# A change to a kernel

A Trainium2 kernel in Tile. Each change is traced through the code before it is run; then its result is given, and at the end why.

## The reference

~~~python
import math
import jax, jax.numpy as jnp
from jax import lax
import numpy as np
D_MODEL = 1024
BATCH = 1
SEQ = 1024
DEPTH = 1
CHUNK = 64
D_MIX = D_MODEL
POOL_W = D_MIX // 2
POOL_WINDOWS = (2, 4, 8, 16)
N_POOL = len(POOL_WINDOWS)
POOL_GROUP = POOL_W // N_POOL
ATT_W = D_MIX - POOL_W
N_HEADS = 8
HEAD_DIM = ATT_W // N_HEADS
LEFT_CHUNKS = 8
BAND = (LEFT_CHUNKS + 1) * CHUNK
MAX_REL = 128
N_REL = 2 * MAX_REL + 1
D_FF = 2816
CONV_K = 3
PLE_DIM = 256
IN_COLS = POOL_W + 3 * ATT_W
EPS = 1e-6
kernel_name = "hybrid_pool_chunkattn_convffn_ple"
def rmsnorm(x, g):
    xf = x.astype(jnp.float32)
    y = xf * lax.rsqrt(jnp.mean(xf * xf, axis=-1, keepdims=True) + EPS)
    return (y * g.astype(jnp.float32)).astype(x.dtype)
def pool_mixer(u, w, b, scale):
    B, S, _ = u.shape
    ug = u.reshape(B, S, N_POOL, POOL_GROUP).astype(jnp.float32)
    cs = jnp.cumsum(ug, axis=1)
    cs = jnp.concatenate([jnp.zeros_like(cs[:, :1]), cs], axis=1)
    t = jnp.arange(S)
    pooled = []
    for gi, win in enumerate(POOL_WINDOWS):
        start = jnp.maximum(t + 1 - win, 0)
        cnt = (t + 1 - start).astype(jnp.float32)
        s = cs[:, t + 1, gi] - cs[:, start, gi]
        pooled.append(s / cnt[None, :, None])
    y = (jnp.stack(pooled, axis=2) - ug).astype(u.dtype)
    y = jnp.einsum('bsgc,gcd->bsgd', y, w) + b.reshape(N_POOL, POOL_GROUP)
    return y.reshape(B, S, POOL_W) * scale
def _rel_index():
    i = np.arange(CHUNK)[:, None]
    j = np.arange(BAND)[None, :]
    dist = i + LEFT_CHUNKS * CHUNK - j
    return (np.clip(dist, -MAX_REL, MAX_REL) + MAX_REL).astype(np.int32)
def chunk_attention(q, k, v, rel_bias):
    B, S, H, Dh = q.shape
    nc = S // CHUNK
    pad = LEFT_CHUNKS * CHUNK
    kp = jnp.pad(k, ((0, 0), (pad, 0), (0, 0), (0, 0)))
    vp = jnp.pad(v, ((0, 0), (pad, 0), (0, 0), (0, 0)))
    bias = rel_bias.astype(jnp.float32)[:, _rel_index()]
    qc = q.reshape(B, nc, CHUNK, H, Dh).transpose(1, 0, 2, 3, 4)
    scale = 1.0 / math.sqrt(Dh)
    band_pos = jnp.arange(BAND)
    def one_chunk(args):
        c, qb = args
        kb = lax.dynamic_slice_in_dim(kp, c * CHUNK, BAND, axis=1)
        vb = lax.dynamic_slice_in_dim(vp, c * CHUNK, BAND, axis=1)
        s = jnp.einsum('bqhd,bkhd->bhqk', qb, kb).astype(jnp.float32) * scale + bias
        valid = band_pos + c * CHUNK >= pad
        s = jnp.where(valid[None, None, None, :], s, -jnp.inf)
        pr = jax.nn.softmax(s, axis=-1).astype(vb.dtype)
        return jnp.einsum('bhqk,bkhd->bqhd', pr, vb)
    out = lax.map(one_chunk, (jnp.arange(nc), qc))
    return out.transpose(1, 0, 2, 3, 4).reshape(B, S, H * Dh)
def causal_dwconv(h, w, b):
    S = h.shape[1]
    hp = jnp.pad(h, ((0, 0), (CONV_K - 1, 0), (0, 0)))
    y = hp[:, 0:S] * w[0]
    for kk in range(1, CONV_K):
        y = y + hp[:, kk:kk + S] * w[kk]
    return y + b
def setup_inputs(seed: int = 0) -> dict:
    key = jax.random.key(seed)
    ks = jax.random.split(key, 20)
    f32 = jnp.float32
    nrm = lambda k, shape, s: (jax.random.normal(k, shape, f32) * s).astype(f32)
    return {
        "x": nrm(ks[0], (BATCH, SEQ, D_MODEL), 1.0),
        "p": nrm(ks[1], (DEPTH, BATCH, SEQ, PLE_DIM), 1.0),
        "norm_mix_g": 1.0 + nrm(ks[2], (DEPTH, D_MODEL), 0.02),
        "w_in": nrm(ks[3], (DEPTH, D_MODEL, IN_COLS), D_MODEL ** -0.5),
        "pool_w": nrm(ks[4], (DEPTH, N_POOL, POOL_GROUP, POOL_GROUP), POOL_GROUP ** -0.5),
        "pool_b": nrm(ks[5], (DEPTH, POOL_W), 0.01),
        "pool_scale": 1.0 + nrm(ks[6], (DEPTH, POOL_W), 0.1),
        "rel_bias": nrm(ks[7], (DEPTH, N_HEADS, N_REL), 0.5),
        "w_out": nrm(ks[8], (DEPTH, D_MIX, D_MODEL), 0.5 * D_MIX ** -0.5),
        "norm_ffn_g": 1.0 + nrm(ks[9], (DEPTH, D_MODEL), 0.02),
        "w_up": nrm(ks[10], (DEPTH, D_MODEL, 2 * D_FF), D_MODEL ** -0.5),
        "conv_w": nrm(ks[11], (DEPTH, CONV_K, D_FF), CONV_K ** -0.5),
        "conv_b": nrm(ks[12], (DEPTH, D_FF), 0.01),
        "w_down": nrm(ks[13], (DEPTH, D_FF, D_MODEL), 0.5 * D_FF ** -0.5),
        "norm_ple_g": 1.0 + nrm(ks[14], (DEPTH, D_MODEL), 0.02),
        "w_ple_gate": nrm(ks[15], (DEPTH, D_MODEL, D_MODEL), D_MODEL ** -0.5),
        "b_ple_gate": nrm(ks[16], (DEPTH, D_MODEL), 0.01),
        "w_ple": nrm(ks[17], (DEPTH, PLE_DIM, D_MODEL), 0.5 * PLE_DIM ** -0.5),
        "final_g": 1.0 + nrm(ks[18], (D_MODEL,), 0.02),
    }
def reference(x, p, norm_mix_g, w_in, pool_w, pool_b, pool_scale, rel_bias, w_out,
              norm_ffn_g, w_up, conv_w, conv_b, w_down, norm_ple_g, w_ple_gate,
              b_ple_gate, w_ple, final_g):
    B, S, _ = x.shape
    h = x
    for i in range(DEPTH):
        hn = rmsnorm(h, norm_mix_g[i])
        z = hn @ w_in[i]
        u = z[..., :POOL_W]
        q, k, v = jnp.split(z[..., POOL_W:], 3, axis=-1)
        q = q.reshape(B, S, N_HEADS, HEAD_DIM)
        k = k.reshape(B, S, N_HEADS, HEAD_DIM)
        v = v.reshape(B, S, N_HEADS, HEAD_DIM)
        a = pool_mixer(u, pool_w[i], pool_b[i], pool_scale[i])
        o = chunk_attention(q, k, v, rel_bias[i])
        h = h + jnp.concatenate([a, o], axis=-1) @ w_out[i]
        hn = rmsnorm(h, norm_ffn_g[i])
        up = hn @ w_up[i]
        gt, val = up[..., :D_FF], up[..., D_FF:]
        gt = causal_dwconv(gt, conv_w[i], conv_b[i])
        h = h + (jax.nn.gelu(gt, approximate=False) * val) @ w_down[i]
        hn = rmsnorm(h, norm_ple_g[i])
        gate = jax.nn.sigmoid(hn @ w_ple_gate[i] + b_ple_gate[i])
        h = h + gate * (p[i] @ w_ple[i])
    return rmsnorm(h, final_g)
_drawn_inputs = setup_inputs
def setup_inputs(seed=0):
    import zlib
    import numpy as np
    out = dict(_drawn_inputs(seed))
    spreads = {}
    factors = {'norm_mix_g': 8.0,
     'pool_b': 42.288,
     'rel_bias': 3.711,
     'norm_ffn_g': 6.795,
     'conv_b': 39.396,
     'norm_ple_g': 64.0,
     'b_ple_gate': 64.0,
     'final_g': 8.423,
     'p': 2.801,
     'w_ple_gate': 4.211,
     'w_ple': 2.81}
    for name, (base, spread) in spreads.items():
        noise = np.random.default_rng([zlib.crc32(name.encode()), seed]).standard_normal(out[name].shape)
        drawn = base * np.exp(spread * noise) if base else spread * noise
        out[name] = __import__('jax').numpy.asarray(drawn.astype(out[name].dtype))
    for name, factor in factors.items():
        out[name] = (out[name] * factor).astype(out[name].dtype)
    return out
~~~

## The kernel

This version passes the check below. Parts that the changes do not touch are left out, as marked.

~~~python
import numpy as np
import concourse.bass as bass
import concourse.tile as tile
from concourse import mybir
F32 = mybir.dt.float32
F32R = mybir.dt.float32r
AF = mybir.ActivationFunctionType
ALU = mybir.AluOpType
P = 128
SEQ = 1024
D = 1024
KT = D // P
NTOK = SEQ // P
N_HEADS = 8
HD = 64
# ... lines 16 to 28 left out
C_PS = C_PB + 4
C_GF = C_PS + 4
C_GP = C_GF + KT
C_BG = C_GP + KT
C_GL = C_BG + KT
# ... lines 34 to 55 left out
AHEAD = 60
UNITS = [(c, ts) for c in range(N_HEADS // 2) for ts in [(0, 1)] + [(t,) for t in range(2, NTOK)]]
NU = len(UNITS)
PER = NU // (N_HEADS // 2)
# ... lines 60 to 66 left out
def block_at(k, t):
    t0, t1 = group_at(t)
    return t1 * t + k if t0 == 0 else 5 * (t - t0) + k - t + 4 - max(0, 4 - t0)
def trunk(tc, xT, pT, vecs, w_qk0, w_in, w_v, bias, counts, pool_w, w_out, w_up, w_down,
          w_gate, w_ple, out):
    nc = tc.nc
    act, dve, pe, pool, sp = nc.scalar, nc.vector, nc.tensor, nc.gpsimd, nc.sync
    with tc.tile_pool(name="sb", bufs=1) as sb, \
            tc.tile_pool(name="ps", bufs=1, space=bass.MemoryType.PSUM) as pp, \
# ... lines 76 to 92 stand in the diff
            return ap.bitcast(F32)
        def mm3(ps, ahi, alo, bhi, blo, first, last, more=False):
            pe.matmul(ps, ahi, bhi, start=first, stop=False, skip_group_check=more)
            pe.matmul(ps, ahi, blo, start=False, stop=False, skip_group_check=more)
            pe.matmul(ps, alo, bhi, start=False, stop=last, skip_group_check=more)
        def split(src, hi, lo, pinned=False):
            both = (act.activation(hi, src, AF.Copy),
                    dve.tensor_tensor(lo, src, rv(hi), ALU.subtract))
            if pinned:
                for i in both:
                    tc.keep_in_program_order(i)
        mhalf = small[:, 0:1]
        pool.memset(mhalf, -0.5)
        pool.memset(ident, 0.0)
        pool.affine_select(out=ident, in_=ident, compare_op=ALU.not_equal, fill=1.0, base=0,
                           pattern=[[-1, P]], channel_multiplier=1)
        act.activation(small[:, 1:2], mhalf, AF.Exp)
# ... lines 110 to 119 stand in the diff
                 + [r(120 + 4 * s + 2 * y, 512).rearrange("p (k c) -> p k c", k=4) for y in range(2)] for s in range(3)]
        PT = [r(132 + 14 * y, 3584).rearrange("p (b x q) -> p b x q", x=2, q=P) for y in range(2)]
        raw = [f(4 * s, 1024) for s in range(2)]
        rstd_bc = f(8, 1024)
        biasb = [f(b, 640) for b in (12, 14.5, 57.875)]
        Sb = [f(b, 640) for b in (17, 19.5)]
        o32 = f(22, 4096).rearrange("p (h t) -> p h t", h=4)
        qk32 = [f(38 + 4 * s, 1024) for s in range(2)]
# ... lines 128 to 138 left out
        def load(src, n=1024):
            t = raw[rawn[0] % 2][:, 0:n]
            rawn[0] += 1
            sp.dma_start(t, src)
# ... lines 143 to 147 left out
        def v_mm(t, k, ps, wv):
            ts_ = slice((t % 4) * P, (t % 4 + 1) * P)
            mm3(ps, XTH[t // 4][:, k, ts_], XTL[t // 4][:, k, ts_], wv[0][:, k], wv[1][:, k],
# ... lines 151 to 153 left out
        def start_mm(k):
            for h in range(2):
                for c in range(2):
                    mm3(PS[:, 2 * c + h], w0h[:, k, c * P:(c + 1) * P], w0l[:, k, c * P:(c + 1) * P],
                        XTH[h][:, k], XTL[h][:, k], k == 0, k == KT - 1)
# ... lines 159 to 163 left out
        dve.memset(rv(warm), 0.0)
# ... lines 165 to 167 left out
        def squared(k):
            act.activation(xraw[k], xraw[k], AF.Square)
            if k:
                dve.tensor_tensor(xraw[0], xraw[0], xraw[k], ALU.add)
        for k in range(KT):
            xs = xraw[k]
            for h in range(2):
                sp.dma_start(xs[:, h * 512:(h + 1) * 512], xT[k, :, h * 512:(h + 1) * 512])
                if k == 0 and h == 0:
                    act.dma_start(vec, vecs)
                if k % 2 and h:
                    sp.dma_start(wvraw[k // 2], w_v[0, :, (k - 1) * 256:(k + 1) * 256])
                if (k, h) in blocks:
                    ka, ke = blocks[k, h]
                    sp.dma_start(wq[:, ka:ke], w_qk0[:, ka * 256:ke * 256].rearrange("p (k c) -> p k c", c=256))
            g = vec[:, C_GMIX + k:C_GMIX + k + 1]
            for h in range(2):
                xk = xs[:, h * 512:(h + 1) * 512]
                act.activation(XTH[h][:, k], xk, AF.Copy, scale=g)
                dve.scalar_tensor_tensor(XTL[h][:, k], xk, g, rv(XTH[h][:, k]), ALU.mult, ALU.subtract)
                if h == 0:
                    split(wq[:, k], w0h[:, k], w0l[:, k])
            if k % 2:
                wv = wvraw[k // 2].rearrange("p (k c) -> p k c", k=2)
                split(wv, wv1[0][:, k - 1:k + 1], wv1[1][:, k - 1:k + 1])
# ... lines 193 to 199 left out
        sp.dma_start(cnt, counts)
        for t in range(NTOK):
            pe.matmul(PS[:, 7, t:t + 1], xraw[0][:, t * P:(t + 1) * P], ones, start=True, stop=True)
        dve.tensor_scalar(rstd_tok, PS[:, 7, 0:NTOK], 1.0 / D, EPS, ALU.mult, ALU.add)
        pool.tensor_tensor(rstd_tok, rstd_tok, mhalf.to_broadcast([P, NTOK]), ALU.pow)
        start_mm(KT - 1)
        start_v(KT - 1)
        def v_outs(t, half, ps):
# ... lines 208 to 214 stand in the diff
            for fn in v_outs(t, half, ps):
                fn()
        def qk_out(c, h, ps):
            hs = slice(h * 512, (h + 1) * 512)
            dve.tensor_tensor(qk32[c][:, hs], ps, rstd_bc[:, hs], ALU.mult)
        laid = set()
        pending, now, owed = [], [0.0], set()
        def push(t, *fns):
            for n, fn in enumerate(fns):
                pending.append((t + 0.8 * n, len(pending), fn))
        def flush():
# ... lines 226 to 228 left out
            for _, _, fn in todo:
                fn()
        def lay(c, x, h):
            z = slice(h * 512, (h + 1) * 512)
            def last(fn):
                fn()
                laid.add((c, x, h))
            src = qk32[x][:, z]
            if x:
                hi, lo = [a[:, z] for a in K[c % 2]]
                return [lambda: act.activation(hi, src, AF.Copy),
                        lambda: last(lambda: dve.tensor_tensor(lo, src, rv(hi), ALU.subtract))]
            hi, lo = [a[:, z] for a in Q]
            return [lambda: act.activation(hi, src, AF.Copy, scale=-0.125),
                    lambda: last(lambda: dve.scalar_tensor_tensor(lo, src, -0.125, rv(hi), ALU.mult, ALU.subtract))]
        later, tail = [], []
        def run_later(n):
            for fn in later[:n]:
                fn()
            del later[:n]
        def rstd_rows(h):
# ... lines 250 to 252 left out
            act.activation(rstd_bc[:, h * 512:(h + 1) * 512], PS[:, 7], AF.Copy)
# ... lines 254 to 260 left out
        for t in range(VT0, NTOK):
# ... lines 262 to 269 left out
        def load_bias(h):
            b = biasb[h % 3]
            sp.dma_start(b, bias[h])
            def turned():
# ... lines 274 to 277 left out
        def softmax(todo, valued):
            for i, (x, b, ps, S, s_) in enumerate(todo):
# ... lines 280 to 287 left out
                def scaled(x=x, S=S, s_=s_):
                    if x:
                        act.activation(S, S, AF.Copy, scale=s_[:, 2:3])
                    else:
                        dve.tensor_scalar(S, S, s_[:, 2:3], None, ALU.mult)
# ... lines 293 to 298 left out
        def scores(u):
            c, ts = UNITS[u]
            Kh, Kl = K[c % 2]
            todo = []
            for z, t in enumerate(ts):
# ... lines 304 to 313 left out
                for x in range(2):
                    p0 = places[x][0]
                    ps = PS[:, p0:p0 + 3:2, 0:wide] if nk > 3 else PS[:, p0, 0:n]
# ... lines 317 to 319 left out
        def probs_t(u):
            c, ts = UNITS[u]
            total = key_tiles(u)
            def place(x, m):
                n = 2 * m + x
                return (2, HD * n) if n < 8 else (6, 384 + HD * (n - 8))
            for x in range(2):
                for m in range(total):
                    bank, col = place(x, m)
                    for y in range(2):
                        pe.transpose(PS[:, bank + y, col:col + HD], Sb[x][halves[y], m * P:(m + 1) * P],
                                     ident[halves[y], halves[y]], tile_position=(HD * y, 0))
            todo, m = [], 0
            for t in ts:
                nk = min(t + 1, BANDT)
                b0 = block_at(t + 1 - nk, t)
                for a, b in ((0, min(nk, 4)), (4, nk)):
                    if b > a:
                        bank, col = place(0, m + a)
                        todo.append((b0 + a, b0 + b, bank, PS[:, bank:bank + 2, col:col + 2 * HD * (b - a)]))
                m += nk
            return todo
        def probs_out(todo, valued):
            for a, b, bank, ps in todo:
                src = ps.rearrange("p a (n q) -> p n a q", q=HD)
                hi, lo = [pt[:, a:b].rearrange("p k x (a q) -> p (k x) a q", a=2) for pt in PT]
                far = bank > 3
                push(3.5 if far else 0.0, lambda hi=hi, src=src: act.activation(hi, src, AF.Copy))
                push((3.55 if valued else 4.4) if far else 2.5 if valued else 3.7,
                     lambda lo=lo, src=src, hi=hi: dve.tensor_tensor(lo, src, rv(hi), ALU.subtract))
        credit, turns, valued = 0.0, [], [False]
        def values(u):
            nonlocal credit
            c_, ts = UNITS[u]
            if not is_last(u):
                return
            t0, t1 = group_at(ts[-1])
            n, by = t1 - t0, 4 if t0 else t1
            while c_ >= 2 and len(v_ready) < t1 or u < NU - 1 and at[0] < 2.3:
# ... lines 359 to 362 left out
            reach = {k: (max(t0, k), min(t1, k + BANDT)) for k in range(max(0, t0 - 4), t1)}
            wide = [k for k, (a, b) in reach.items() if b - a == n]
# ... lines 365 to 367 left out
            free = (bankn[0] + 1) % 2
            if n == 2:
                bank = free if u < NU - 1 else 5
                Os = [PS[:, bank, 256 * j:256 * j + 256] for j in range(2)]
            else:
                Os = [PS[:, bank, 0:n * P] for bank in (5, free)]
            todo = [(part, k) for part in range(2) for k in keys]
            for j in range(2):
# ... lines 376 to 382 stand in the diff
            for j in range(2):
                a = halves[j]
                dve.tensor_tensor(o32[a, c_, t0 * P:t1 * P], Os[j][a], otmp[a, 0:n * P], ALU.add)
        nw = [0]
        bankn = [0]
        at = [0]
        blocks_, ready = [8 + 1, 4 + 1, 8 + 2, 4 + 2, 8 + 3, None, 4 + 3, 2, 3, 0, 1], {}
        wvr, wv2, there = [], [], set()
        def slot(last=None):
            if last is not None:
                assert unit_at[0] >= NU - 1
                return [None] + [r((142, 156)[last] + 2 * y, 512).rearrange("p (k c) -> p k c", k=4) for y in range(2)]
            nw[0] += 1
            return wring[(nw[0] - 1) % 3]
        def split_later(parts, soon=False):
            t = now[0] - 0.3 if soon else max(5.2, now[0] + 0.4)
            for i, (name, src, hi, lo) in enumerate(parts):
                def low(name=name, src=src, hi=hi, lo=lo):
                    (pool if name[0] in (4 + 1, 8 + 2, 4 + 2, 8 + 3, 2) else dve).tensor_tensor(lo, src, rv(hi), ALU.subtract)
                    there.add(name)
                push(t + 0.7 * i * (not soon), lambda src=src, hi=hi: act.activation(hi, src, AF.Copy))
                push(t + (0.25 + 0.02 * i if soon else 0.8 + 0.7 * i), low)
        def v_weights(z):
            wv2.append([w[0] for w in (slot(), slot())] if z == 0 else [slot()[0], r(156, 1024).rearrange("p (k c) -> p k c", k=4)])
            split_later([(("v", z, k), wvr[z][:, k], wv2[z][0][:, k], wv2[z][1][:, k])
                         for k in (slice(0, 2), slice(2, 4))], z == 1)
        def v_load(z):
            wvr.append(load(w_v[1, :, z * 1024:(z + 1) * 1024]).rearrange("p (k c) -> p k c", k=4))
        def weights(ct, half):
            if (ct, half) in ready:
                return
            if half == 0:
                raws_[ct] = load(w_in[ct]).rearrange("p (k c) -> p k c", k=KT)
            _, hi, lo = slot(half if ct == blocks_[-1] else None)
            ready[ct, half] = hi, lo
            split_later([((ct, half), raws_[ct][:, 4 * half:4 * half + 4], hi, lo)], ct == 4 + 3)
        raws_ = {}
        def project(ct, evac, wait=None):
# ... lines 421 to 423 left out
            behind = blocks_[blocks_.index(ct) + 1] if ct != blocks_[-1] else ""
            for h in range(2):
                bankn[0] += 1
                bank = bankn[0] % 2
                if bank in owed:
                    flush()
                for k in range(KT):
# ... lines 431 to 434 left out
                    hi, lo = ready[ct, k // 4]
                    mm3(PS[:, bank], hi[:, k % 4], lo[:, k % 4], XTH[h][:, k], XTL[h][:, k], k == 0, k == KT - 1)
                    if (h, k) == ((1, 0) if behind == blocks_[-1] else (0, 2)) and behind != "":
                        v_load(0) if behind is None else weights(behind, 0)
# ... lines 439 to 444 left out
                if wait:
                    while not all((wait[0], x, h) in laid for x in wait[1]):
# ... lines 447 to 449 left out
        def project_v():
# ... lines 451 to 453 left out
            for t0 in range(0, NTOK, 2):
                bankn[0] += 1
                bank = bankn[0] % 2
# ... lines 457 to 461 left out
                for i, (t, z) in enumerate(order):
                    ps = PS[:, bank, 256 * (t % 2):256 * (t % 2) + 256]
# ... lines 464 to 473 left out
                for z in range(2):
                    t = t0 + z
                    hi, lo = v_outs(t, 1, PS[:, bank, 256 * z:256 * z + 256])
# ... lines 477 to 487 left out
        def project_u(g):
            def evac(h, ps):
                hs = slice(h * 512, (h + 1) * 512)
# ... lines 491 to 496 left out
            eng, queue = (pool, later) if g != 1 else (dve, tail)
# ... lines 498 to 521 left out
        def mix(g, between=None):
            yh, yl = ya[g]
            a32 = a32s[g % 2]
            for h in range(2):
                hs = slice(h * 512, (h + 1) * 512)
                ps = PS[:, 6 + h]
                gs = slice(g * P, (g + 1) * P)
                mm3(ps, pwh[:, gs], pwl[:, gs], yh[:, hs], yl[:, hs], True, True)
                act.activation(a32[:, hs], ps, AF.Identity, bias=pbs[:, g:g + 1],
                               scale=vec[:, C_PS + g:C_PS + g + 1])
            if between:
                between()
            for h in range(2):
                hs = slice(h * 512, (h + 1) * 512)
# ... lines 536 to 575 left out
        def unit(u):
# ... lines 577 to 579 left out
            if u < NU:
                c, ts = UNITS[u]
# ... lines 582 to 654 left out
        HS = [slice(0, 512), slice(512, 1024)]
        H = [f(8 + 4 * d, 1024) for d in range(KT)]
# ... lines 657 to 661 left out
        class Norm:
            def __init__(self, ts, acc, sq, ssq_bank, out_bank, whole=True):
                self.whole = whole
                self.ts, self.acc, self.sq, self.n = ts, acc, sq, 0
                self.nt = (ts.stop - ts.start) // P
                z = nst[0]
                self.ssq = PS[:, ssq_bank, 4 * z:4 * z + self.nt]
                self.out = PS[:, out_bank, 0:self.nt * P]
                self.s = stat[z % len(stat)][:, 0:self.nt]
                nst[0] += 1
            def add(self, d, eng=dve):
                src = H[d][:, self.ts]
                self.q = self.sq[self.n % len(self.sq)]
                if self.n == 0:
                    act.activation(self.acc, src, AF.Square)
                else:
                    act.activation(self.q, src, AF.Square)
                    if self.n < KT - 1 or self.whole:
                        eng.tensor_tensor(self.acc, self.acc, self.q, ALU.add)
                self.n += 1
            def sums(self):
                for t in range(self.nt):
                    ts_ = slice(t * P, (t + 1) * P)
                    pe.matmul(self.ssq[:, t:t + 1], self.acc[:, ts_], ones, start=True, stop=self.whole)
                    if not self.whole:
                        pe.matmul(self.ssq[:, t:t + 1], self.q[:, ts_], ones, start=False, stop=True)
                dve.tensor_scalar(self.s, self.ssq, 1.0 / D, EPS, ALU.mult, ALU.add)
                pool.tensor_tensor(self.s, self.s, mhalf.to_broadcast([P, self.nt]), ALU.pow)
            def rows(self, dst=None):
                for t in range(self.nt):
                    pe.transpose(self.out[:, t * P:(t + 1) * P], self.s[:, t:t + 1].to_broadcast([P, P]), ident)
                if dst is not None:
                    act.activation(dst, self.out, AF.Copy)
# ... lines 695 to 697 left out
        norm_a = Norm(HS[0], tmp[0], tmp[2:3], 6, 6)
        norm_b = Norm(HS[1], tmp[1], tmp[3:4], 6, 6, False)
# ... lines 700 to 704 left out
        v_pool = tc.tile_pool(name="v", bufs=1)
        V = v_pool.__enter__().tile([P, SEQ], F32, name="V")
# ... lines 707 to 743 left out
        def summed(to, a, b, op=ALU.add):
# ... lines 745 to 775 left out
        def product(bank, first):
            i = done[0]
            prepare(i + 1)
            form = forms[order[i][1]]
# ... lines 780 to 786 left out
        b11, b21, b12, b22 = hn[0][0:4], hn[0][4:8], hn[1][0:4], hn[1][4:8]
# ... lines 788 to 820 left out
        def keep(dst, bank, scale=1.0):
            with tc.high_priority(AHEAD):
                act.activation(dst, PS[:, bank], AF.Copy, scale=scale)
        def seed(to, bank, scale=1.0):
# ... lines 825 to 868 left out
        def values_in(ts, negative=None):
# ... lines 870 to 883 left out
        def store(dst, ts=slice(0, SEQ)):
# ... lines 885 to 898 left out
        def down_mm(d, h, bank, ws, gs):
            for i in range(2):
                w_, a = ws[i], gs[i]
                mm3(PS[:, bank], w_[0][:, d * P:(d + 1) * P], w_[1][:, d * P:(d + 1) * P],
                    a[:, h * 512:(h + 1) * 512], a[:, 1024 + h * 512:1024 + (h + 1) * 512], i == 0, i == 1)
        def down_add(d, h, bank):
            dve.tensor_tensor(H[d][:, HS[h]], H[d][:, HS[h]], PS[:, bank], ALU.add)
# ... lines 906 to 931 left out
        split_done, asked = set(), set()
# ... lines 933 to 947 left out
        def ask():
            if not raws:
                return
            for side in "wa":
                for kind in ("one", "grow"):
                    queue = todo_of[side, kind]
                    while queue:
# ... lines 955 to 961 left out
                        grown = parts(side, g, n)[1]
# ... lines 963 to 981 left out
        def split_next(pinned=False):
# ... lines 983 to 993 left out
            for side in "wa":
                sign = -1.0 if side == "a" and n in NEGATIVE else 1.0
                for j in range(2):
                    t = raws[side, buffer(side, n), j]
                    hi, lo = pairs[side, j]
# ... lines 999 to 1007 left out
        def down_next():
# ... lines 1009 to 1012 left out
            for d in range(4):
                for j in range(2):
                    (whi, wlo), (ahi, alo) = pairs["w", j], pairs["a", j]
                    ds_ = slice(d * P, (d + 1) * P)
                    mm3(PS[:, 4 + d], whi[:, ds_], wlo[:, ds_], ahi, alo, fresh and j == 0, j == 1, not fresh)
                to, h = {1: (4, 1), 5: (4, 1), 6: (4, 1), 7: (4, 1), 2: (0, 0), 4: (4, 0), 3: (0, 1)}[n]
# ... lines 1019 to 1023 left out
        def downs(fi, at):
            return {n: [down_next] for i, n in enumerate(steps[fi]) if i in at}
        for fi in range(4):
            up(fi, negative(fi))
            if fi == 0:
                b_pool = tc.tile_pool(name="bq", bufs=1)
                bp = b_pool.__enter__()
# ... lines 1031 to 1033 left out
                for s, side in enumerate("wa"):
                    for j in range(2):
                        p_ = spots[2 * s + j]
                        pairs[side, j] = p_[:, 0:512], p_[:, 512:1024]
                        for q, kind in enumerate(("one", "grow")):
# ... lines 1039 to 1042 left out
            if fi == 2:
                for d in range(4):
                    for a, b, op in ((H[4 + d][:, HS[0]], H[4 + d][:, HS[1]], ALU.subtract),
                                     (H[d][:, HS[1]], H[4 + d][:, HS[1]], ALU.add)):
# ... lines 1047 to 1054 left out
        gv2 = [r(64 + 8 * s, 2048) for s in range(2)]
        wd2 = [(r(8 * s, 1024), r(8 * s + 4, 1024)) for s in range(2)]
        wp = [(r(44 + 8 * k, 1024), r(48 + 8 * k, 1024)) for k in range(2)]
        pt = [[(r(b, 512), r(b + 2, 512)) for b in (96 + 16 * h, 104 + 16 * h)] for h in range(2)]
        banks = (4, 5, 6, 7, 0, 2, 1, 3)
# ... lines 1060 to 1062 left out
        for k in range(2):
            pieces += [(w_ple[k, :, ts], wp[k][0][:, ts], wp[k][1][:, ts]) for ts in HS]
        for z, fi in enumerate(last_f):
            pieces += [(w_down[fi, :, ts], wd2[z][0][:, ts], wd2[z][1][:, ts]) for ts in HS]
        pieces += [(pT[k, :, HS[1]], *pt[1][k]) for k in range(2)]
        npiece = [0]
        def late_pairs(n):
            for _ in range(n):
                src, hi, lo = pieces[npiece[0]]
                t = late[npiece[0]]
                npiece[0] += 1
                with tc.issue_after(newest[0].ins):
                    sp.dma_start(t, src)
                split(t, hi, lo, True)
        up(last_f[0], None, downs(last_f[0], (3, 5)))
        hooks = downs(last_f[1], (0, 2, 4, 6))
        hooks.setdefault(1, []).insert(0, lambda: store(gv2[0]))
        for n, many in ((6, 2), (7, 4), (4, 6)):
# ... lines 1081 to 1158 stand in the diff
        def emit(norm):
            n = 1024 // (norm.nt * P)
            for d in range(0, KT, n):
                h_ = HH[:, d:d + n, norm.ts]
# ... lines 1163 to 1231 stand in the diff
                o, ps = outs[t][:, zs], PS[:, turned[t][z]]
                if t:
                    dve.tensor_scalar(o, ps, norm.s[:, t:t + 1], None, ALU.mult)
# ... lines 1235 to 1242 stand in the diff
    w_in = i["w_in"][0]
    w_up = i["w_up"][0]
    d = {}
    d["xT"] = c(x.T).reshape(KT, P, SEQ)
    d["pT"] = c(i["p"][0, 0].T).reshape(2, P, SEQ)
    def cols(v, n):
        return np.asarray(v).reshape(n, P).T
    cw = i["conv_w"][0]
    d["vecs"] = c(np.concatenate(
        [cols(i["norm_mix_g"][0], KT)] + [cols(cw[j], NF) for j in range(3)]
        + [cols(i["conv_b"][0], NF), cols(i["pool_b"][0], 4), cols(i["pool_scale"][0], 4)]
        + [cols(i[n], KT) for n in ("norm_ffn_g", "norm_ple_g", "b_ple_gate", "final_g")], axis=1))
    wt = w_in.reshape(KT, P, 16, P).transpose(2, 1, 0, 3)
    d["w_qk0"] = c(np.concatenate([wt[4], wt[8]], axis=2)).reshape(P, KT * 2 * P)
    d["w_in"] = c(wt[:12]).reshape(12, P, D)
    d["w_v"] = c(w_in[:, 1536:].reshape(KT, P, 2, 256).transpose(2, 1, 0, 3)).reshape(2, P, KT * 256)
    ii = np.arange(P)[:, None] + 512 - np.arange(BANDT * P)[None, :]
    d["bias"] = c(i["rel_bias"][0][:, np.clip(ii, -MAX_REL, MAX_REL) + MAX_REL])
    d["counts"] = np.tile((1.0 / np.arange(1, 17)).astype(np.float32)[None, :], (P, 1))
    d["pool_w"] = c(i["pool_w"][0].transpose(1, 0, 2)).reshape(P, 512)
# ... lines 1263 to 1269 stand in the diff
    import concourse.bacc as bacc
    from concourse.bass_utils import run_bass_kernel_spmd
    data = _layout({k: np.asarray(v) for k, v in inputs.items()})
    nc = bacc.Bacc("TRN2", target_bir_lowering=False, num_devices=1, dynamic_dma_scratch_size=1024)
    arrays, args = {}, []
    for name, a in data.items():
        arrays[f"in_{name}"] = a
        args.append(nc.dram_tensor(f"in_{name}", a.shape, mybir.dt.from_np(a.dtype), kind="ExternalInput").ap())
    out = nc.dram_tensor("out_h", (D * SEQ,), F32, kind="ExternalOutput").ap()
    with tile.TileContext(nc) as tc:
        trunk(tc, *args, out)
    r = run_bass_kernel_spmd(nc, [arrays], core_ids=[0])
    o = r.results[0]["out_h"]
    return np.concatenate([o[:D * 768].reshape(D, 768).T, o[D * 768:].reshape(256, D)]).reshape(1, SEQ, D)
~~~

## The check

Each version is built for the chip and then run in the instruction-level simulator with its race detector on. The run must end, and the outputs must be finite and agree with the reference within bounds. A version can fail by a data race, a semaphore race, a deadlock, NaN or inf, wrong values, a read of memory that it has not written, or a refusal by the build. The simulator fills memory that was never written with NaN and refuses most reads of bytes that still belong to an earlier tile. Tile gives a tile its slot at its first write; tiles of one tag take their slots in the order in which the code first writes them, while other ready work may be reordered; a deadlock over slots is found when the kernel is built.

## Change 1, to the kernel above

~~~diff
--- before.py
+++ after.py
@@ -76,17 +76,21 @@
             tc.manual_schedule(engines={mybir.EngineType.PE}):
         vec = sb.tile([P, NVEC], F32, name="vec")
         small = sb.tile([P, 88], F32, name="small")
-        R = sb.tile([P, 32768], F32R, name="R")
+        R = sb.tile([P, 24576], F32R, name="R")
         F = sb.tile([P, 15488], F32, name="F")
         ident = sb.tile([P, P], F32, name="ident")
         PS = pp.tile([P, 8, 512], F32, name="PS")
+        r_pool = tc.tile_pool(name="r2", bufs=1)
+        R2 = r_pool.__enter__().tile([P, 8192], F32R, name="R2")
         b_pool = tc.tile_pool(name="b1", bufs=1)
         B = b_pool.__enter__().tile([P, 8192], F32R, name="B")
         KW = 256
         def r(kb, n):
             if kb >= 128:
                 return B[:, int((kb - 128) * KW):int((kb - 128) * KW) + n]
-            return R[:, int(kb * KW):int(kb * KW) + n]
+            to, kb = ((R, kb) if kb < 16 else (R2, kb - 16) if kb < 32 else (R, kb - 16) if kb < 80 else
+                      (R2, kb - 64) if kb < 96 else (R, kb - 32))
+            return to[:, int(kb * KW):int(kb * KW) + n]
         def f(kb, n):
             return F[:, int(kb * KW):int(kb * KW) + n]
         def rv(ap):
@@ -110,10 +114,8 @@
         rstd_tok = small[:, 8:16]
         st = [small[:, b:b + 3] for b in (24, 27, 30, 33, 56, 59, 62, 66)]
         cnt = small[:, 40:56]
-        xh = [r(32 * h, 8192) for h in range(2)]
-        XTH = [a[:, 0:4096].rearrange("p (k t) -> p k t", k=KT) for a in xh]
-        XTL = [a[:, 4096:8192].rearrange("p (k t) -> p k t", k=KT) for a in xh]
-        V = r(64, 8192).rearrange("p (k h c) -> p k h c", k=NTOK, h=N_HEADS)
+        XTH, XTL = [[r(32 * h + 16 * y, 4096).rearrange("p (k t) -> p k t", k=KT) for h in range(2)] for y in range(2)]
+        V = [r(64 + 4 * t, 1024).rearrange("p (h c) -> p h c", h=N_HEADS) for t in range(NTOK)]
         Q = [r(96 + 4 * x, 1024) for x in range(2)]
         K = [[r(104 + 8 * s + 4 * x, 1024) for x in range(2)] for s in range(2)]
         wring = [[r(120 + 4 * s, 1024).rearrange("p (k c) -> p k c", k=4)]
@@ -208,7 +210,7 @@
             s = rstd_tok[:, t:t + 1]
             pv = ps.rearrange("p (h c) -> p h c", h=4)
             hs = slice(4 * half, 4 * half + 4)
-            hi, lo = V[:, t, hs, 0:HD], V[:, t, hs, HD:2 * HD]
+            hi, lo = V[t][:, hs, 0:HD], V[t][:, hs, HD:2 * HD]
             return (lambda: act.activation(hi, pv, AF.Copy, scale=s),
                     lambda: dve.scalar_tensor_tensor(lo, pv, s, rv(hi), ALU.mult, ALU.subtract))
         def v_out(t, half, ps):
@@ -376,7 +378,7 @@
                 for n_, (part, k) in enumerate(todo):
                     a, b = reach[k]
                     b0 = block_at(k, a)
-                    pe.matmul(Os[j][:, (a - t0) * P:(b - t0) * P].rearrange("p (t q) -> p t q", q=P), V[:, k, 2 * c_ + j],
+                    pe.matmul(Os[j][:, (a - t0) * P:(b - t0) * P].rearrange("p (t q) -> p t q", q=P), V[k][:, 2 * c_ + j],
                               PT[part][:, b0:b0 + by * (b - a - 1) + 1:by, j], start=n_ == 0, stop=n_ == len(todo) - 1)
             for j in range(2):
                 act.activation(otmp[halves[j], 0:n * P], Os[j][halves[1 - j]], AF.Copy)
@@ -1081,78 +1083,143 @@
             hooks.setdefault(n, []).insert(0, lambda many=many: late_pairs(many))
         up(last_f[1], gv2[1], hooks)
         b_pool.__exit__(None, None, None)
+        v_pool.__exit__(None, None, None)
+        r_pool.__exit__(None, None, None)
         b_pool = tc.tile_pool(name="po", bufs=1)
-        PO = b_pool.__enter__().tile([P, 7168], F32, name="PO")
-        po = [PO[:, 512 * n:512 * (n + 1)] for n in range(14)] + [V[:, 0:512], V[:, 512:1024]]
+        PO = b_pool.__enter__().tile([P, 8192], F32, name="PO")
+        po = [PO[:, 512 * n:512 * (n + 1)] for n in range(16)]
+        g_pool = tc.tile_pool(name="g12", bufs=1)
+        G12 = g_pool.__enter__().tile([P, 8192], F32R, name="G12")
         for d in range(4):
             dve.tensor_tensor(H[4 + d][:, HS[0]], H[4 + d][:, HS[0]], H[4 + d][:, HS[1]], ALU.add)
-        wg = [(r(b, 1024), r(b + 4, 1024)) for b in (16, 24, 80, 88, 44, 52)] + [(r(b, 1024), r(b + 8, 1024)) for b in (96, 112)]
-        hp = [[(r(b, 512), r(b + 2, 512)) for b in bs]
-              for bs in ((100, 108, 116, 124, 32, 36, 40, 60), (0, 4, 8, 12, 64, 68, 72, 76))]
-        rawg = [f(44, 1024), f(48, 1024), f(52.25, 1024)]
-        ng = [0]
-        def gate_weights(ks):
-            for k in ks:
-                t = rawg[ng[0] % 3]
-                ng[0] += 1
-                sp.dma_start(t, w_gate[k])
-                split(t, *wg[k])
+        GF = {n: [(r(b, 512), r(b + 2, 512)) for b in bs] for n, bs in {
+            6: (100, 108, 116, 124), 4: (44, 48, 52, 56), 7: (0, 4, 8, 12), 5: (96, 104, 112, 120),
+            3: (64, 68, 72, 76)}.items()}
+        for n in (1, 2):
+            GF[n] = [(G12[:, b * 512:(b + 1) * 512], G12[:, (b + 1) * 512:(b + 2) * 512]) for b in range(8 * n - 8, 8 * n, 2)]
+        WG = [[r(b + 2 * y, 512).rearrange("p (k c) -> p k c", k=4) for y in range(2)] for b in (32, 36, 40, 60)]
         rst2 = f(48.25, SEQ)
-        norm_a = Norm(HS[0], f(56.25, 512), [f(58.25, 512)], 5, 1)
-        norm_b = Norm(HS[1], f(52.25, 512), [f(54.25, 512)], 4, 1)
-        def weighted2(h, k, src=None):
-            hi, lo = hp[h][k]
-            src, g = H[k][:, HS[h]] if src is None else src, vec[:, C_GP + k:C_GP + k + 1]
-            act.activation(hi, src, AF.Copy, scale=g)
-            dve.scalar_tensor_tensor(lo, src, g, rv(hi), ALU.mult, ALU.subtract)
-        def normed2(k):
-            t = f(44 + 2 * (k % 2), 512)
-            dve.tensor_tensor(t, H[k][:, HS[1]], rst2[:, HS[1]], ALU.mult)
-            weighted2(1, k, t)
-        ple_banks = (0, 1, 2, 4, 5, 6, 7, 3)
+        norm_a = Norm(HS[0], f(56.25, 512), [f(58.25, 512)], 3, 3)
+        norm_b = Norm(HS[1], f(52.25, 512), [f(54.25, 512)], 4, 4)
+        rawg = [f(44 + 2 * s, 512) for s in range(2)]
+        grown = [f(56.25, 512), f(58.25, 512)]
+        zt, t7 = [f(2 * s, 512) for s in range(2)], [f(2 * s, 512) for s in range(4)]
+        b22, t6, t4 = f(48.25, 512), [f(50.25, 512), f(40, 512)], f(42, 512)
+        outs = [f(40, 1024), f(44, 1024)]
+        BX, BY = (4, 5, 6, 7), (0, 1, 2, 3)
+        BW, BZ = (4, 5, 4, 5), (6, 7, 6, 0)
+        gorder = [(p, n) for n in (1, 2) for p in range(4)]
+        for q in (0, 2):
+            gorder += [(p, n) for n in (6, 7, 4, 5) for p in (q, q + 1)]
+            gorder += [(p, 3) for p in ((0,) if q == 0 else (1, 2, 3))]
+        gsource = {1: ((0, 0),), 2: ((0, 1),), 4: ((4, 1),), 7: ((4, 0), (0, 0)), 5: ((4, 0), (4, 1)),
+                   6: ((4, 0), (4, 1), (0, 0)), 3: ((0, 1),)}
+        gfetched, gprepared, gdone = [0], [0], [0]
+        graw, gowner = {}, [None] * len(rawg)
+        def gfetch(upto):
+            while gfetched[0] < min(upto, len(gorder)):
+                p, n = gorder[gfetched[0]]
+                if n in (6, 3):
+                    if p >= len(grown):
+                        return
+                    if gdone[0] < 2:
+                        return
+                    t = grown[p]
+                    if n == 3 and (p, 6) not in graw:
+                        return
+                else:
+                    free = [z for z, o in enumerate(gowner) if o is None]
+                    if not free:
+                        return
+                    gowner[free[0]] = (p, n)
+                    t = rawg[free[0]]
+                for z, (o, half) in enumerate(gsource[n]):
+                    src = w_gate[p + o, :, half * 512:(half + 1) * 512]
+                    if z or n == 3:
+                        pool.dma_start(t, src, accum_op=ALU.add)
+                    else:
+                        sp.dma_start(t, src)
+                graw[p, n] = t
+                gfetched[0] += 1
+        def gprepare(upto, eng=pool):
+            while gprepared[0] < min(upto, len(gorder)):
+                i = gprepared[0]
+                gfetch(i + 1)
+                p, n = gorder[i]
+                hi, lo = WG[i % 4]
+                src = graw[p, n].rearrange("p (k c) -> p k c", k=4)
+                with tc.high_priority(AHEAD):
+                    act.activation(hi, src, AF.Copy)
+                    eng.tensor_tensor(lo, src, rv(hi), ALU.subtract)
+                if (p, n) in gowner:
+                    gowner[gowner.index((p, n))] = None
+                gprepared[0] += 1
+                gfetch(gprepared[0] + 4)
+        def gproduct(bank, first, ts=slice(0, 512), more=False):
+            p, n = gorder[gdone[0]]
+            hi, lo = WG[gdone[0] % 4]
+            for k in range(4):
+                bh, bl = GF[n][k]
+                mm3(PS[:, bank, ts], hi[:, k], lo[:, k], bh[:, ts], bl[:, ts], first and k == 0, k == 3,
+                    not first)
+            if not more:
+                gdone[0] += 1
+                gprepare(gdone[0] + 4)
+        def gain(k):
+            return vec[:, C_GP + k:C_GP + k + 1]
+        def form(n, k, src, scale=None):
+            hi, lo = GF[n][k]
+            if scale is None:
+                split(src, hi, lo)
+            else:
+                act.activation(hi, src, AF.Copy, scale=scale)
+                dve.scalar_tensor_tensor(lo, src, scale, rv(hi), ALU.mult, ALU.subtract)
         def ple_mm(h, d, bank):
             ds_ = slice(d * P, (d + 1) * P)
             for k in range(2):
                 mm3(PS[:, bank], wp[k][0][:, ds_], wp[k][1][:, ds_], *pt[h][k], k == 0, k == 1)
             act.activation(po[8 * h + d], PS[:, bank], AF.Copy)
+        ple_banks = (0, 1, 2, 4, 5, 6, 7, 3)
         for d in range(KT):
             ple_mm(0, d, ple_banks[d])
-        gate_weights(range(4))
+        gprepare(4, dve)
+        for d in range(KT):
+            ple_mm(1, d, ple_banks[d])
         for d in range(KT):
             down_mm(d, 0, banks[d], wd2, gv2)
             down_add(d, 0, banks[d])
-            norm_a.add(d)
-            ple_mm(1, d, banks[(d + 4) % 8])
+            norm_a.add(d, pool)
+            form(1 if d < 4 else 2, d % 4, H[d][:, HS[0]], gain(d))
         for d in range(4):
             dve.tensor_tensor(H[d][:, HS[1]], H[d][:, HS[1]], H[4 + d][:, HS[1]], ALU.subtract)
-        for k in range(KT):
-            weighted2(0, k)
-        gate_weights(range(4, 8))
-        for d in range(KT):
-            down_mm(d, 1, banks[d], wd2, gv2)
-            down_add(d, 1, banks[d])
-        for d in range(KT):
-            norm_b.add(d)
-        def gate_mm(d, a, b, bank, amid=None):
-            ds_ = slice(d * P, (d + 1) * P)
-            ts_ = slice(a % 512, a % 512 + b - a)
-            for k in range(KT):
-                hi, lo = hp[a // 512][k]
-                mm3(PS[:, bank, 0:b - a], wg[k][0][:, ds_], wg[k][1][:, ds_], hi[:, ts_], lo[:, ts_],
-                    k == 0, k == KT - 1)
-                if k == 5 and amid:
-                    amid()
-        def gate_out(d, a, b, bank, t):
-            t, ps = t[:, 0:b - a], PS[:, bank, 0:b - a]
-            if a < 512:
-                dve.tensor_tensor(t, ps, rst2[:, a:b], ALU.mult)
-                ps = t
-            act.activation(t, ps, AF.Sigmoid, bias=vec[:, C_BG + d:C_BG + d + 1])
-            dve.tensor_tensor(t, po[8 * (a // 512) + d][:, a % 512:a % 512 + b - a], t, ALU.mult)
-            dve.tensor_tensor(H[d][:, a:b], H[d][:, a:b], t, ALU.add)
+        for z, d in enumerate((0, 4, 1, 5, 2, 6, 3, 7)):
+            down_mm(d, 1, banks[z], wd2, gv2)
+            down_add(d, 1, banks[z])
+            norm_b.add(d, pool)
+            if d > 3:
+                k, s = d - 4, d % 2
+                act.activation(b22, H[d][:, HS[1]], AF.Copy, scale=gain(d))
+                dve.scalar_tensor_tensor(t7[k], H[k][:, HS[1]], gain(k), b22, ALU.mult, ALU.subtract)
+                dve.scalar_tensor_tensor(t6[s], H[k][:, HS[0]], gain(k), t7[k], ALU.mult, ALU.subtract)
+                form(6, k, t6[s])
+                dve.scalar_tensor_tensor(t4, H[d][:, HS[0]], gain(d), t6[s], ALU.mult, ALU.subtract)
+                form(4, k, t4)
+        for k in range(4):
+            form(7, k, t7[k])
+        for k in range(4):
+            pool.tensor_tensor(t7[k], H[k][:, HS[0]], H[k][:, HS[1]], ALU.subtract)
+            form(5, k, t7[k], gain(k))
+        rawg += [f(40 + 2 * s, 512) for s in range(2)]
+        gowner += [None] * 2
         def final_g(d, ts):
             h_ = H[d][:, ts]
             act.activation(h_, h_, AF.Copy, scale=vec[:, C_GL + d:C_GL + d + 1])
+        def gate_out(d, a, b, t, ps=None):
+            t = t[:, 0:b - a]
+            dve.tensor_tensor(t, t if ps is None else ps, rst2[:, a:b], ALU.mult)
+            act.activation(t, t, AF.Sigmoid, bias=vec[:, C_BG + d:C_BG + d + 1])
+            dve.tensor_tensor(t, po[8 * (a // 512) + d][:, a % 512:a % 512 + b - a], t, ALU.mult)
+            dve.tensor_tensor(H[d][:, a:b], H[d][:, a:b], t, ALU.add)
         HH = f(8, 8192).rearrange("p (d t) -> p d t", d=KT)
         out_f = out[0:D * 768].rearrange("(d t) -> d t", t=768)
         out_t = out[D * 768:].rearrange("(t d) -> t d", d=D)
@@ -1163,69 +1230,107 @@
                 dve.tensor_tensor(h_, h_, norm.out.unsqueeze(1).to_broadcast([P, n, norm.nt * P]), ALU.mult)
                 for e in range(d, d + n):
                     sp.dma_start(out_f[e * P:(e + 1) * P, norm.ts], H[e][:, norm.ts])
-        turned = [(0, 1), (3, 7)]
-        outs = [f(40, 1024), f(44, 1024)]
+        turned = [(2, 3), (4, 5)]
         def turn(es):
             for t in range(2):
                 for e in es:
                     pe.transpose(PS[:, turned[t][e // 4], e % 4 * P:(e % 4 + 1) * P],
                                  H[e][:, 768 + t * P:896 + t * P], ident)
-        zt = [f(2 * s, 512) for s in range(4)]
-        whole = KT - 3
-        units = [(0, d, 0, 512) for d in range(KT)] + [(1, d, 512, 1024) for d in range(whole)]
-        units += [(g, d, 256 * g + 256, 256 * g + 512) for g in (1, 2) for d in range(whole, KT)]
-        squares, square = f(52.25, 512), f(54.25, 512)
-        last = [Norm(slice(0, 512), f(40, 512), [f(42, 512)], 4, 1),
-                Norm(slice(512, 768), squares[:, 0:256], [square[:, 0:256]], 4, 0),
-                Norm(slice(768, 1024), squares[:, 256:512], [square[:, 256:512]], 4, 1, False)]
+        last = [Norm(slice(0, 512), f(4, 512), [f(6, 512)], 1, 1)]
+        nzt = [0]
+        def spare():
+            nzt[0] += 1
+            return zt[(nzt[0] - 1) % len(zt)]
         def add_both(d):
-            act.activation(square if d else squares, H[d][:, HS[1]], AF.Square)
-            if d:
+            n = last[1].n
+            act.activation(square if n else squares, H[d][:, HS[1]], AF.Square)
+            if n:
                 dve.tensor_tensor(squares, squares, square, ALU.add)
-            last[1].n = last[2].n = d + 1
-        def scaled():
-            last[1].rows()
-            emit(last[1])
-        gate_banks = (7, 2, 3)
-        for i, (g, d, a, b) in enumerate(units):
-            gate_mm(d, a, b, gate_banks[i % 3], scaled if (g, d) == (2, whole + 1) else None)
-            if i == 0:
-                norm_a.sums()
-                continue
+            last[1].n = last[2].n = n + 1
+        def first_half(d, bank):
+            gate_out(d, 0, 512, spare(), PS[:, bank])
+            last[0].add(d, pool)
+            final_g(d, HS[0])
+        def second_half(d, t, ps=None):
+            gate_out(d, 512, 1024, t, ps)
+            add_both(d)
+            final_g(d, HS[1])
+        def quick(fn, *args, **kw):
+            with tc.high_priority(AHEAD):
+                fn(*args, **kw)
+        def gstep():
+            p, n = gorder[gdone[0]]
+            x, y, w, z = BX[p], BY[p], BW[p], BZ[p]
+            gproduct({1: x, 2: x, 6: y, 7: y, 4: w, 5: z, 3: z}[n], n in (1, 5))
+            if n == 1:
+                quick(act.activation, PS[:, y], PS[:, x], AF.Copy, scale=-1.0)
+            elif n == 2:
+                first_half(p, x)
+            elif n == 6:
+                quick(act.activation, kept_u[p % 2], PS[:, y], AF.Copy)
+            elif n == 7:
+                quick(act.activation, PS[:, w], PS[:, y], AF.Copy)
+            elif n == 4:
+                first_half(p + 4, w)
+            elif n == 5:
+                k = kept_p[p % 2]
+                quick(act.activation, k, PS[:, z], AF.Copy)
+                quick(dve.tensor_tensor, PS[:, z], PS[:, z], kept_u[p % 2], ALU.subtract)
+                dve.tensor_tensor(k, PS[:, y], k, ALU.subtract)
+                second_half(p + 4, k)
+            elif n == 3:
+                second_half(p, spare(), PS[:, z])
+        after = {(0, 1): norm_a.sums, (1, 1): lambda: norm_a.rows(rst2[:, HS[0]]), (1, 2): norm_b.sums,
+                 (2, 2): lambda: norm_b.rows(rst2[:, HS[1]]),
+                 (0, 2): lambda: [form(3, k, H[4 + k][:, HS[1]], gain(4 + k)) for k in range(4)]}
+        def run_to(end):
+            while gorder[gdone[0]] != end:
+                at_ = gorder[gdone[0]]
+                gstep()
+                after.get(at_, lambda: None)()
+        run_to((0, 6))
+        g_pool.__exit__(None, None, None)
+        g_pool = tc.tile_pool(name="gk", bufs=1)
+        GK = g_pool.__enter__().tile([P, 8192], F32, name="GK")
+        gk = [GK[:, 512 * n:512 * (n + 1)] for n in range(16)]
+        grown += gk[0:2]
+        zt += gk[8:10]
+        kept_u, kept_p, squares, square = gk[2:4], gk[4:6], gk[6], gk[7]
+        last += [Norm(slice(512, 768), squares[:, 0:256], [square[:, 0:256]], 1, 1),
+                 Norm(slice(768, 1024), squares[:, 256:512], [square[:, 256:512]], 1, 1, False)]
+        run_to((1, 3))
+        ends = [(p, h) for h in range(2) for p in (1, 2, 3)]
+        gprepare(len(gorder))
+        base = gdone[0]
+        for i, (p, h) in enumerate(ends):
+            gdone[0] = base + p - 1
+            ts = slice(h * 256, h * 256 + 256)
+            gproduct(BZ[p], False, ts, True)
+            a = 512 + h * 256
+            gate_out(p, a, a + 256, spare(), PS[:, BZ[p], ts])
+            last[1 + h].add(p)
+            final_g(p, slice(a, a + 256))
             if i == 1:
-                norm_a.rows(rst2[:, HS[0]])
+                last[0].sums()
             if i == 2:
-                norm_b.sums()
-            for z in ((0, 1) if i == 1 else (i,)):
-                gz, dz, az, bz = units[z]
-                gate_out(dz, az, bz, gate_banks[z % 3], zt[z % 4])
-                if bz - az == 512 and gz:
-                    add_both(dz)
-                else:
-                    last[gz].add(dz)
-                final_g(dz, slice(az, bz))
-            if i == 3:
-                norm_b.rows(rst2[:, HS[1]])
-            if 3 <= i < 7:
-                for k in range(2 * i - 6, 2 * i - 4):
-                    normed2(k)
-            if (g, d) in ((1, 2), (2, whole)):
-                last[g - 1].sums()
-            if (g, d) == (1, 3):
                 last[0].rows()
                 emit(last[0])
+            if i == 4:
+                last[1].sums()
+        last[1].rows()
+        emit(last[1])
         norm = last[-1]
-        ssq = PS[:, 4:6, 40]
+        ssq = PS[:, 1:8:6, 300]
         def last_sums(src, first):
             for t in range(2):
                 pe.matmul(ssq[:, t:t + 1], src[:, t * P:(t + 1) * P], ones, start=first, stop=not first)
-        turn(range(6))
+        turn((0, 4, 5, 6, 7, 1))
         last_sums(norm.acc, True)
-        turn(range(6, 7))
+        turn((2,))
         last_sums(norm.q, False)
         dve.tensor_scalar(norm.s, ssq, 1.0 / D, EPS, ALU.mult, ALU.add)
         pool.tensor_tensor(norm.s, norm.s, mhalf.to_broadcast([P, 2]), ALU.pow)
-        turn(range(7, KT))
+        turn((3,))
         for z in range(2):
             zs = slice(z * 512, (z + 1) * 512)
             for t in range(2):
@@ -1235,8 +1340,8 @@
                 else:
                     act.activation(o, ps, AF.Copy, scale=norm.s[:, t:t + 1])
                 (act if z > t else sp).dma_start(out_t[t * P:(t + 1) * P, zs], o)
+        g_pool.__exit__(None, None, None)
         b_pool.__exit__(None, None, None)
-        v_pool.__exit__(None, None, None)
 def _layout(i):
     c = np.ascontiguousarray
     x = i["x"][0]
@@ -1263,7 +1368,7 @@
     d["w_out"] = c(i["w_out"][0].reshape(8, P, 2, 512).transpose(2, 0, 1, 3))
     d["w_up"] = c(w_up.reshape(KT, P, 2, NF, P).transpose(3, 2, 1, 0, 4)).reshape(NF, 2, P, D)
     d["w_down"] = c(i["w_down"][0].reshape(NF, P, D))
-    d["w_gate"] = c(i["w_ple_gate"][0].reshape(KT, P, D))
+    d["w_gate"] = c(i["w_ple_gate"][0].reshape(KT, P, KT, P).transpose(2, 1, 0, 3)).reshape(KT, P, D)
     d["w_ple"] = c(i["w_ple"][0].reshape(2, P, D))
     return d
 def kernel(**inputs):
~~~

### Trace

1. Hunks in order.
   - `R` shrinks to 24576 elements and `R2` (8192) gets pool "r2", with `r()` remapped.
   - `XTH`/`XTL` and `V` become per-piece views, and two `V` uses are re-indexed.
   - After the last `up`, `v_pool` and `r_pool` close. `PO` becomes 8192 and `G12` is opened.
   - The gate matmul becomes seven block products over `gorder`, with seeds in PSUM banks 0-7. `G12` is later replaced by `GK`.
   - The tail uses new banks for `turned`, `last` and `ssq`. `w_gate` is laid out per output block.

2. Space. The "sb" tiles lose 32768 bytes and `R2` takes 32768, so the first phase totals the same. Later, old `R` 131072 + `V` 4096 + `PO` 28672 = 163840. New `R` 98304 + `PO` 32768 + `G12` 32768 = 163840. `GK` replaces `G12` at equal size. Exits run b, v, r and then g, b, in stack order. No growth.

3. Does any `r()` view straddle a seam (16, 32, 80, 96)?
   - `XTH[0]` is 0-16 and `XTL[0]` is 16-32 (`R2` 0-16).
   - `XTH[1]` is 32-48 and `XTL[1]` is 48-64.
   - `V[3]` ends at 80. `V[4]` starts at 80, and `V[7]` ends at 96 (`R2` 32).
   - `gv2` is 64-80, `wd2` is 0-16 and `wp` is 44-60.
   
   All fit. Left-out lines use `r` too, and those views cannot be checked here.

4. Is `R2` touched after its exit? The new views are 100..128, 44..60, 0..16, 96..124, 64..80, 32..44 and 60..64. None is in 16-32 or 80-96. `GF[4]` overlays `wp`, but both `ple_mm` loops precede `form(4, ...)`. `GF[7]` overlays `wd2` and is formed after the second down loop. `GF[3]` overlays `gv2` and is formed after (0,2). `GF[5]` overlays `pt`, already read. Tile orders these reuses inside one tile.

5. Float scratch. `b22` at 48.25 and `t6[0]` at 50.25 sit inside `rst2` (48.25-52.25), which is written only by the later `rows`. `grown` reuses `norm_a`'s buffers at 56.25 and 58.25. The guard `if gdone[0] < 2: return` makes the first such fetch come in the `gproduct` for (1,1), after `norm_a.sums` was traced behind (0,1). The sums' read is therefore earlier in the program, and the DMA gets a dependency on it. 58.25 + 2 = 60.25, under 60.5.

6. Fetch loop. `gorder` is 0-7 = n 1, 2; 8, 9 = (0,6), (1,6); 10-15; 16 = (0,3); 17, 18 = (2,6), (3,6); 25-27 = (1,3), (2,3), (3,3).
   - First trip: `gprepare(4, dve)` fetches index 0 to slot 0, splits it, frees it, then fetches 1 and 2. Index 3 finds no slot and returns. The next trip frees slot 0 and index 3 enters.
   - Middle: index 17 needs `grown[2]`. When `gdone` reaches 8, preparation stands at 12 and fetching at most at 16. `grown += gk[0:2]` runs then, so `graw[2, 6]` exists before use.
   - Last: at `gdone` = 25 all 28 are prepared. `WG` slots 1, 2, 3 hold the three n = 3 weights, and `gdone[0] = base + p - 1` gives 25, 26, 27.
   
   `(0, 3)` adds into `grown[0]` after (0,6) was split. The loop closes.

7. `gstep` at (0,6) comes after the exit of `G12`. All n = 1, 2 products are traced by then, and the release waits on their reads. The first write of `GK` can follow. `last` has three entries before the first `add_both` at index 14.

8. Algebra, with A from the weights and B from gained H. F7 = B12-B22, F6 = B11-F7, F4 = B21-F6, F5 = B11-B12, F3 = B22.
   - y = -P1+P6+P7 = A21B11 + A22(B11-B12+B22).
   - y + P4 = A21B11 + A22B21, which is right.
   - y - P5 = A21B12 + A22B22, right.
   - P5 - (P6-P1) + P3 = A11B12 + A12B22, right.
   - P1+P2 is the first block.
   
   The layout `transpose(2, 1, 0, 3)` gives w_gate[d][p][k][c], so a half is four k blocks. H[4+k][HS1] is still ungated when `form(3, ...)` runs, because `second_half(p + 4)` begins at index 14.

9. Operand rules. GpSimd's operations (`gprepare`, `norm.add(d, pool)`) have SBUF operands only. `dve.tensor_tensor(PS[:, z], PS[:, z], kept_u...)` and `k = PS[y] - k` each take one PSUM input, within the Trainium skill's limit of one. The accumulating DMAs go from `pool`, the only queue allowed, with fp32 on both sides. The second one to a buffer reads what the first wrote, and Tile tracks that dependency.

10. Seeded accumulation. The Trainium skill's PSUM page says a ScalarE write does not set written-bits, so a start=False matmul adds only where an earlier matmul left them set.
    - Banks 0, 1, 2 were written over 512 columns by the second down loop.
    - Bank 5 (w, p = 1) was written by P1 and P2.
    - Bank z is started by P5 with `n in (1, 5)`.
    - Bank 4 for p = 2 follows (0,4), which is full width.
    
    Two are special. Bank 3 (y, p = 3) and bank 4 (w, p = 0) host `norm_a` and `norm_b`, whose `sums` matmuls have start=True and clear the bank.

11. What restores them? `rows` transposes four 128-column blocks over all 512 columns of the same bank. By the skill's PSUM page an fp32 transpose sets its bits, so the bank is covered again unless each transpose also carries the clearing flag. In that case only columns 384-511 would remain set, and (3,6) and (0,4) would overwrite the seed elsewhere. The flag of `pe.transpose` is not visible in the printed lines. This stays open, as a wrong-value risk.

12. Tail. `last[0]` uses bank 1 after (1,5), the last y use for p = 1. `ssq` puts the two open groups in banks 1 and 7, so neither start clears the other. Column 300 lies outside `last[1].rows` (0-255). `turned` takes banks 2-5, free by then. Norm counts are 8 for `last[0]`, and 5 + 3 = 8 for the halves. At the eighth, `whole=False` leaves q to the second `last_sums`.

13. Weighing. Space, seams, fetch order, algebra and tail close. The riskiest new access is the start=False product onto the seeds in banks 3 and 4 after the norms. The line that closes it is the full-width `pe.transpose(self.out[:, t * P:(t + 1) * P], ...)`, provided it does not clear its neighbours' bits. Sharing one bank for sums and rows, with full coverage, fits that use. The forecast is a pass, with wrong values as the main alternative.

Verdict before the run: it passes the check (chance of passing: 66 in 100).

### Result

The version gave wrong values.

~~~text
output 0 (1, 1024, 1024): relative error 4.979e-02 (under 2e-2 is asked for); farthest at (0, 0, 546): -4.332286834716797 for 3.8632333278656006
~~~

## Trying a fix

Step 11 left this fault open. The farthest element, (0, 0, 546), is token 0 in output block 4: columns 0-383 of bank 4 at (0,4). Bank 3 at (3,6) fits likewise. Both norms need banks that a start=True product refills before seeded use.

~~~diff
--- before.py
+++ after.py
@@ -1100,6 +1100,6 @@
         WG = [[r(b + 2 * y, 512).rearrange("p (k c) -> p k c", k=4) for y in range(2)] for b in (32, 36, 40, 60)]
         rst2 = f(48.25, SEQ)
-        norm_a = Norm(HS[0], f(56.25, 512), [f(58.25, 512)], 3, 3)
-        norm_b = Norm(HS[1], f(52.25, 512), [f(54.25, 512)], 4, 4)
+        norm_a = Norm(HS[0], f(56.25, 512), [f(58.25, 512)], 7, 7)
+        norm_b = Norm(HS[1], f(52.25, 512), [f(54.25, 512)], 6, 6)
         rawg = [f(44 + 2 * s, 512) for s in range(2)]
         grown = [f(56.25, 512), f(58.25, 512)]
@@ -1281,6 +1281,6 @@
             elif n == 3:
                 second_half(p, spare(), PS[:, z])
-        after = {(0, 1): norm_a.sums, (1, 1): lambda: norm_a.rows(rst2[:, HS[0]]), (1, 2): norm_b.sums,
-                 (2, 2): lambda: norm_b.rows(rst2[:, HS[1]]),
+        after = {(0, 1): norm_a.sums, (1, 1): lambda: norm_a.rows(rst2[:, HS[0]]), (2, 2): norm_b.sums,
+                 (3, 2): lambda: norm_b.rows(rst2[:, HS[1]]),
                  (0, 2): lambda: [form(3, k, H[4 + k][:, HS[1]], gain(4 + k)) for k in range(4)]}
         def run_to(end):
~~~

Bank 7 holds norm_a before (3,1) restarts it, and bank 6 holds norm_b between the evacuation of (2,2) and the restart at (0,5). Banks 3 and 4 then keep the full-width bits of the second down loop and of (0,2). `rst2` for the second half is still written before `second_half`. No space or fetch count changes. The remaining risk is a second numerical fault hidden behind the first. Chance of passing: 86 in 100.

The patched version passed the check.

The pass bears out the clearing of banks 3 and 4, and the patch cures the fault: the seeds keep written-bits over all 512 columns. It was not run on a chip. It gives up one product of lead for `norm_b`, whose sums and rows each come one step later. Another remedy would restore the bits with a full-width `start=True` matmul before each seed. The moves of the two norms were tested only together.

## Why change 1 failed

A matmul without `first_mm` adds only where TensorE's bits are set, and each `first_mm` clears those bits over its whole bank on the quadrants it writes, by the Trainium skill's PSUM page. The last of the four transposes in `rows` therefore decides which columns keep a seed. By the same rule a chip would give wrong sums without an error. The old gate was immune: each of its groups started at `k == 0`.

The trace in hindsight. Step 11 reached the fault and even named (3,6) and (0,4), with columns 384-511 as survivors. It left the transpose flag open, and step 13 then weighed it away with "Sharing one bank for sums and rows, with full coverage, fits that use".

Coverage was assumed to add up across four transposes. If each one clears the bank, only what the last one wrote stays marked. The same page quotes four transposes packed in one bank "all with psum_accumulate_flags=0x1", harmless because nothing accumulates.

Here something does: `first and k == 0` is False for n = 6 and n = 4. Reading that sentence against `(2, 2): lambda: norm_b.rows(rst2[:, HS[1]])`, which runs before (0,4), was good reason to forecast wrong values. The flag that `pe.transpose` carries is not printed; that each one clears its bank is inferred from the failure and from the pass of the patch. The algebra in step 8, the fetch order in step 6 and the `ssq` banks in step 12 hold, and the patched version leaves all three as they were.

To carry over. When a change accumulates with start=False onto a PSUM seed that ScalarE or VectorE wrote, list the last starting matmul or transpose in that bank on each of the quadrants it writes before it; on a quadrant, only the columns marked since that last clear will add. Count each transpose as possibly clearing the whole bank.
